# A change to a kernel

A Trainium2 kernel in raw Bass. Each change is traced through the code before it is run; then its result is given, and at the end why.

## The inputs

From the reference program:

~~~python
D_MODEL = 1024
BATCH = 1
SEQ = 512
DEPTH = 1
HEAD_DIM = 64
RWKV_WIDTH = D_MODEL // 2
RWKV_HEADS = RWKV_WIDTH // HEAD_DIM
ATTN_WIDTH = D_MODEL - RWKV_WIDTH
ATTN_HEADS = ATTN_WIDTH // HEAD_DIM
MIX_WIDTH = RWKV_WIDTH + ATTN_WIDTH
DECAY_RANK = 64
ICLR_RANK = 64
GATE_RANK = 128
RWKV_SPLITS = (RWKV_WIDTH, 2 * RWKV_WIDTH, 3 * RWKV_WIDTH, 3 * RWKV_WIDTH + DECAY_RANK, 3 * RWKV_WIDTH + DECAY_RANK + ICLR_RANK)
RWKV_COLS = 3 * RWKV_WIDTH + DECAY_RANK + ICLR_RANK + GATE_RANK
IN_COLS = RWKV_COLS + 3 * ATTN_WIDTH
DILATED_PATTERNS = ((128, 1), (512, 4), (2048, 16))
ROPE_THETA = 10000.0
PEER_HEADS = 8
PEER_N_KEYS = 128
PEER_N_EXPERTS = PEER_N_KEYS * PEER_N_KEYS
PEER_QUERY_DIM = 256
PEER_SUBKEY_DIM = PEER_QUERY_DIM // 2
PEER_TOPK = 16
PEER_TOKEN_BLOCK = 128
RMS_EPS = 1e-6
GN_EPS = 64e-5
kernel_name = 'hybrid_rwkv7_dilated_attn_peer'
_drawn_inputs = setup_inputs
def setup_inputs(seed: int = 0) -> dict:
    key = jax.random.key(seed)
    ks = jax.random.split(key, 22)
    L, D = DEPTH, D_MODEL
    f32 = jnp.float32
    def nrm(k, shape, scale):
        return jax.random.normal(k, shape, f32) * scale
    return {
        'x': nrm(ks[0], (BATCH, SEQ, D), 1.0),
        'norm_mix': 1.0 + nrm(ks[1], (L, D), 0.02),
        'w_in': nrm(ks[2], (L, D, IN_COLS), D ** -0.5),
        'rwkv_mu': jax.random.uniform(ks[3], (L, RWKV_COLS), f32),
        'rwkv_w0': jax.random.uniform(ks[4], (L, RWKV_WIDTH), f32, -6.0, -1.0),
        'rwkv_w_up': nrm(ks[5], (L, DECAY_RANK, RWKV_WIDTH), 0.1),
        'rwkv_a0': nrm(ks[6], (L, RWKV_WIDTH), 0.1),
        'rwkv_a_up': nrm(ks[7], (L, ICLR_RANK, RWKV_WIDTH), 0.5 * ICLR_RANK ** -0.5),
        'rwkv_g_up': nrm(ks[8], (L, GATE_RANK, RWKV_WIDTH), GATE_RANK ** -0.5),
        'rwkv_k_k': 0.85 + nrm(ks[9], (L, RWKV_WIDTH), 0.02),
        'rwkv_k_a': 1.0 + nrm(ks[10], (L, RWKV_WIDTH), 0.02),
        'rwkv_r_k': nrm(ks[11], (L, RWKV_HEADS, HEAD_DIM), 0.1),
        'rwkv_gn_w': 1.0 + nrm(ks[12], (L, RWKV_WIDTH), 0.02),
        'rwkv_gn_b': nrm(ks[13], (L, RWKV_WIDTH), 0.02),
        'w_out': nrm(ks[14], (L, MIX_WIDTH, D), MIX_WIDTH ** -0.5),
        'norm_ffn': 1.0 + nrm(ks[15], (L, D), 0.02),
        'peer_w_q': nrm(ks[16], (L, D, PEER_HEADS * PEER_QUERY_DIM), D ** -0.5),
        'peer_sub_keys': nrm(ks[17], (L, 2, PEER_N_KEYS, PEER_SUBKEY_DIM), PEER_SUBKEY_DIM ** -0.5),
        'peer_u': nrm(ks[18], (L, PEER_N_EXPERTS, D), D ** -0.5),
        'peer_v': nrm(ks[19], (L, PEER_N_EXPERTS, D), 0.5),
        'norm_final': 1.0 + nrm(ks[20], (D,), 0.02),
    }
def setup_inputs(seed=0):
    import zlib
    import numpy as np
    out = dict(_drawn_inputs(seed))
    spreads = {}
    factors = {}
    for name, (base, spread) in spreads.items():
        noise = np.random.default_rng([zlib.crc32(name.encode()), seed]).standard_normal(out[name].shape)
        drawn = base * np.exp(spread * noise) if base else spread * noise
        out[name] = jnp.asarray(drawn.astype(out[name].dtype))
    for name, factor in factors.items():
        out[name] = (out[name] * factor).astype(out[name].dtype)
    return out
~~~

## The kernel

This version passes the check below. Parts that the changes do not touch are left out, as marked.

~~~python
from contextlib import ExitStack
import concourse.bass as bass
import concourse.mybir as mybir
import numpy as np
F32 = mybir.dt.float32
F32R = mybir.dt.float32r
U32 = mybir.dt.uint32
ALU = mybir.AluOpType
ACT = mybir.ActivationFunctionType
AX = mybir.AxisListType.X
P = 128
D = 1024
# ... lines 13 to 15 left out
HD = 64
HP = 4
NHD = 2 * HP
C = 64
NCH = T // C
NRW = 14
NQK = 8
NV = 4
NWIN = NRW + NQK + NV
# ... lines 25 to 58 left out
def build_constants():
# ... lines 60 to 76 left out
        m = 1 << level
        put(f"level{level}", (s // (2 * m) == t // (2 * m)) & (s // m % 2 == 0) & (t // m % 2 == 1))
    put("eye", s == t)
    put("level0_t", (s // 2 == t // 2) & (s < t))
    put("block_ones", (r[:, None] // HD == r[None, :] // HD))
    put("ones", np.ones((P, P)))
    for j in range(HP):
        head = 2 * j + r // HD
        put(f"to_head{j}", head[:, None] == r[None, :] % (2 * HP))
        put(f"from_head{j}", r[:, None] == head[None, :])
    inv_freq = np.float32(10000.0) ** (-np.arange(0, HD, 2, dtype=np.float32) / np.float32(HD))
    ang = np.arange(T, dtype=np.float32)[None, :] * inv_freq[r % (HD // 2)][:, None]
    put("cos", np.cos(ang))
    put("sin", np.sin(ang) * np.where(r % HD < HD // 2, -1.0, 1.0)[:, None])
    cols = []
    for delta in range(TT - 1, -1, -1):
        dist = delta * P + r[:, None] - r[None, :]
        n = ((dist >= 0) & (dist <= 128)).astype(int)
        n += (dist >= 0) & (dist % 4 == 0)
        n += (dist >= 0) & (dist % 16 == 0)
        cols.append(np.where(n > 0, np.log(np.maximum(n, 1)), -1e30))
    put("attn_bias", np.concatenate(cols, axis=1))
    put("keep", np.tile((np.arange(T) % C != 0), (P, 1)))
    return np.concatenate(parts, axis=1)
build_constants()
NCONST = max(b for _, b in CONST_COLS.values())
NKEEP = CONST_COLS["row_starts"][1]
NSCAN = CONST_COLS["level0_t"][1]
PARAM_COLS = {}
_at = 0
for _name, _n in (("g_mix", KT), ("mu", NRW), ("w0", HP), ("a0", HP), ("k_k", HP), ("k_a", HP), ("r_k", HP),
                  ("gn_w", HP), ("gn_b", HP), ("g_ffn", KT)):
    PARAM_COLS[_name] = (_at, _at + _n)
    _at += _n
NPARAM = _at
class Steps:
    def __init__(self, eng, own, counts):
        self.eng, self.own, self.counts, self.last = eng, own, counts, None
    def do(self, ins, signal=None):
        sem = self.own if signal is None else signal
        ins.then_inc(sem, 1)
        self.counts[sem.name] = self.counts.get(sem.name, 0) + 1
        self.last = (sem, self.counts[sem.name])
    def settle(self):
        self.eng.wait_ge(*self.last)
class Shared:
    pass
def next_stage(nc, S):
    for s in S.cleared:
        nc.release_semaphore(s)
    for s in S.stage:
        nc.gpsimd.sem_clear(s)
    S.cleared, S.stage = S.stage, []
def bc(ap, axis, n):
    ap = ap.unsqueeze(axis)
    shape = list(ap.shape)
    shape[axis] = n
    return ap.to_broadcast(shape)
def three_pass(nc, out, w_hi, w_lo, m_hi, m_lo, first, last):
    nc.tensor.matmul(out, w_hi, m_hi, start=first, stop=False)
    nc.tensor.matmul(out, w_hi, m_lo, start=False, stop=False)
    return nc.tensor.matmul(out, w_lo, m_hi, start=False, stop=last)
def stay_warm(nc, S, bank, n):
    for _ in range(n):
        nc.tensor.matmul(S.ps[:, bank, 0:P], S.const("ident"), S.const("ident"), start=True, stop=True)
def project_and_attend(nc, S, dram):
    sem = S.sem
    with ExitStack() as ctx:
        def sb(name, shape, dt=F32):
            return ctx.enter_context(nc.sbuf_tensor(name, shape, dt))
        NS = HP * TT
        xt = sb("x_t", [P, KT, T])
        sq = S.qk
        rstd = sb("x_rstd", [P, T])
        rstd_col = sb("x_rstd_col", [P, TT])
        xn_hi = sb("xn_hi", [P, KT, T], F32R)
        xn_lo = sb("xn_lo", [P, KT, T], F32R)
        raw = sb("win_raw", [P, RAW, D])
        w_hi = sb("win_hi", [P, SPL, D], F32R)
        w_lo = sb("win_lo", [P, SPL, D], F32R)
        zb = sb("z_shift", [P, 2, T + 1])
        zd = sb("z_delta", [P, 2, T])
        tmp = sb("rope_tmp", [P, 2, T])
        rot = zd
        R3 = 3
        over_x = xt[:, :, :].rearrange("p k t -> p (k t)")
        sm = over_x[:, 0:R3 * 2 * T].rearrange("p (r e t) -> p r e t", r=R3, e=2)
        bias = over_x[:, R3 * 2 * T:R3 * 2 * T + T]
        small = over_x[:, (R3 * 2 + 1) * T:]
        mx, nmx, den, rden, nrm, to_head = (small[:, i * 2 * NS:(i + 1) * 2 * NS] for i in range(6))
        to_head = to_head.rearrange("p (j h) -> p j h", j=HP)
        ksq = over_x[:, 0:HP * T].rearrange("p (j t) -> p j t", j=HP)
        sums = over_x[0:NHD, HP * T:HP * T + T]
        a = CONST_COLS["cos"][0] - NSCAN
        probs = (S.gate[:, 1:3, :].rearrange("p a t -> p (a t)"), S.consts[:, a:a + 2 * T])
        pt = [x.rearrange("p (e j q) -> p e j q", e=2, j=TT) for x in probs]
        K, V, WA = S.zm[:, 4:8, :], S.zm[:, 8:12, :], S.zm[:, 12, :]
        NZ1 = 9
        NV0 = NZ1
        NQ0 = NV0 + NV
        NF0 = NQ0 + NQK
        EARLY_Z = list(range(4, 13))
        LATE_Z = [13, 0, 1, 2, 3]
        ORDER = (EARLY_Z + [NRW + NQK + i for i in range(NV)] +
                 [NRW + (i // 2 if i % 2 == 0 else HP + i // 2) for i in range(NQK)] + LATE_Z)
        NFILL = len(LATE_Z)
        UNITS = (8, 4, 2, 3, 2, 2, 3, 2, 2, 3, 2, 2, 3, 2)
        FILLED = [sum(UNITS[:i + 1]) // KT for i in range(len(UNITS))]
        AHEAD = 6
        SUM_AT = 4
        s_param, s_const, s_rest = sem("p_param"), sem("p_const"), sem("p_rest")
        s_rot, s_sin = [sem(f"p_rot{i}") for i in range(2)], sem("p_sin")
        s_sum = sem("p_sum")
        s_x = [sem(f"p_x{k}") for k in range(KT)]
        s_first = [sem(f"p_first{e}") for e in range(2)]
        s_raw = [sem(f"p_raw{i}") for i in range(RAW)]
        s_sq, s_ms, s_mean, s_rstd = sem("p_sq"), sem("p_ms"), sem("p_mean"), sem("p_rstd")
        s_xhi, s_xlo, s_col, s_colc = sem("p_xhi"), sem("p_xlo"), sem("p_col"), sem("p_colc")
        s_hi, s_lo, s_mm, s_out, s_zero = (sem("p_hi"), sem("p_lo"), sem("p_mm"), sem("p_out"),
                                           sem("p_zero"))
        s_z, s_vtok, s_roped = sem("p_z"), sem("p_vtok"), sem("p_roped")
        s_warm, s_hi_half, s_lo_half = sem("p_warm"), sem("p_hi_half"), sem("p_lo_half")
        s_sc, s_bias, s_neg, s_exp, s_prob = sem("a_sc"), sem("a_bias"), sem("a_neg"), sem("a_exp"), sem("a_prob")
        s_tr, s_pt, s_val, s_mix, s_wide = sem("a_tr"), sem("a_pt"), sem("a_val"), sem("a_mix"), sem("a_wide")
        s_vtr, s_vt, s_sums, s_rows, s_sumt = (sem("a_vtr"), sem("a_vt"), sem("a_sum"), sem("a_rows"),
                                               sem("a_sumt"))
        s_ksq, s_ssum, s_nrm, s_inv, s_invt, s_kki = (sem("a_ksq"), sem("a_ssum"), sem("a_nrm"), sem("a_inv"),
                                                      sem("a_invt"), sem("a_kki"))
        NWARM = 15
        halves = [slice(e * D // 2, (e + 1) * D // 2) for e in range(2)]
        block = ctx.enter_context(nc.Block())
        def z_bank(n):
            if n >= NF0:
                return 4 + (n - NF0) % 2
            return (0, 1, 2, 4, 5, 6)[n] if n < AHEAD else n % 3
        def taken(n):
            return n + 1 if n < NZ1 else n - NV + 1
        def bank_free(n):
            if n < AHEAD:
                return 0
            if n < NZ1:
                return n - 5
            if n < NQ0 + 3:
                return NZ1
            if n < NF0:
                return taken(n - 3)
            return taken(n - 2) if n >= NF0 + 2 else 0
        def qk_row(x):
            return x // 2 if x % 2 == 0 else HP + x // 2
        def halves_of_heads():
            return [(a * HD + e * HD // 2, a * HD + (1 - e) * HD // 2) for a in range(2) for e in range(2)]
        def turned_v(j, part):
            cp, hd = divmod(part, 2)
            turned = S.ps[:, 3, :].rearrange("p (q c) -> p q c", c=P)
            return (S.v_chunk[hd * C:(hd + 1) * C, :, j, :].rearrange("p (q e) i -> p q e i", e=2)[:, :, cp, :],
                    turned[cp * C:(cp + 1) * C, :, hd * HD:(hd + 1) * HD])
        def at(i):
            p, t = divmod(i, TT)
            return p, TT - 1 - t
        def width(i):
            return (at(i)[1] + 1) * P
        def both(x, i):
            return x[:, 2 * i:2 * i + 2]
        @block.sync
        def _(sp):
            def swap(x):
                sp.wait_ge(s_out, taken(NQ0 + x))
                if x >= 2:
                    sp.wait_ge(s_sin, x - 1)
                for to, frm in halves_of_heads():
                    sp.dma_start(rot[to:to + HD // 2, x % 2, :],
                                 S.qk[frm:frm + HD // 2, qk_row(x), :]).then_inc(s_rot[x % 2], 16)
            for n in range(NWIN):
                if n >= RAW:
                    sp.wait_ge(s_lo, n - RAW + 1)
                if n:
                    sp.dma_start(raw[:, n % RAW, :], dram["win_t"][ORDER[n]]).then_inc(s_raw[n % RAW], 16)
                else:
                    for k in range(KT):
                        sp.dma_start(xt[:, k, :], dram["x_t"][k]).then_inc(s_x[k], 16)
                if NQ0 + 4 <= n < NF0 + 4:
                    swap(n - NQ0 - 4)
                if n == 1:
                    sp.dma_start(S.consts_late[:, :], dram["consts"][:, 0:NKEEP]).then_inc(s_const, 16)
                    sp.dma_start(S.consts[:, :], dram["consts"][:, NSCAN:]).then_inc(s_const, 16)
                    sp.dma_start(S.consts_scan[:, :], dram["consts"][:, NKEEP:NSCAN]).then_inc(s_const, 16)
                if n == 3:
                    sp.dma_start(S.up[:, :, :], dram["up"]).then_inc(s_rest, 16)
                    sp.dma_start(S.g_final[:, :], dram["g_final"]).then_inc(s_rest, 16)
        @block.gpsimd
        def _(pool):
            st = Steps(pool, S.own_pool, S.counts)
            st.do(pool.memset(zb[:, :, 0:1], 0.0), s_zero)
            for k in range(1, KT):
                pool.wait_ge(s_sq, k + 1)
                if k > 1:
                    pool.wait_ge(s_sum, k - 1)
                st.do(pool.tensor_tensor(sq[:, 0, :], sq[:, 0, :], sq[:, k, :], ALU.add), s_sum)
            pool.wait_ge(s_const, 48)
            pool.wait_ge(s_xlo, KT)
            for j in range(HP):
                pool.wait_ge(s_z, j + 1)
                st.do(pool.tensor_scalar(to_head[:, j, :], S.const(f"to_head{j}")[:, 0:NHD], S.param("k_k", j),
                                         S.param("k_k", j), ALU.mult, ALU.mult), s_ksq)
                st.do(pool.tensor_tensor(ksq[:, j, :], K[:, j, :], K[:, j, :], ALU.mult), s_ksq)
        @block.scalar
        def _(act):
            st = Steps(act, S.own_act, S.counts)
            act.dma_start(S.params[:, :], dram["params"]).then_inc(s_param, 16)
            for e in range(2):
                act.dma_start(raw[:, 0, halves[e]], dram["win_t"][ORDER[0]][:, halves[e]]).then_inc(s_first[e], 16)
            def high_x(k):
                act.wait_ge(s_x[k], 16)
                st.do(act.activation(xn_hi[:, k, :], xt[:, k, :], ACT.Copy, scale=S.param("g_mix", k)), s_xhi)
            def high_first(e):
                act.wait_ge(s_first[e], 16)
                st.do(act.activation(w_hi[:, 0, halves[e]], raw[:, 0, halves[e]], ACT.Copy), (s_hi_half, s_hi)[e])
            def high(n):
                act.wait_ge(s_raw[n % RAW], 16 * ((n - (n % RAW == 0)) // RAW + 1))
                if n >= SPL:
                    act.wait_ge(s_mm, n - SPL + 1)
                st.do(act.activation(w_hi[:, n % SPL, :], raw[:, n % RAW, :], ACT.Copy), s_hi)
            def exps(i):
                act.wait_ge(s_neg, i + 1)
                for e in range(2):
                    n = 2 * i + e
                    st.do(act.activation(sm[:, i % R3, e, 0:width(i)], sm[:, i % R3, e, 0:width(i)], ACT.Exp,
                                         bias=nmx[:, n:n + 1], accum_out=den[:, n:n + 1]), s_exp)
            def take(i):
                t = at(i)[1]
                act.wait_ge(s_tr, i + 1)
                if i >= 2:
                    act.wait_ge(s_val, i - 1)
                st.do(act.activation(pt[i % 2][:, :, 0:t + 1, :],
                                     S.ps[:, 2:4, 0:width(i)].rearrange("p e (j q) -> p e j q", q=P), ACT.Copy),
                      s_pt)
            def pair(p):
                act.wait_ge(s_val, TT * (p + 1))
                st.do(act.activation(S.mixed[:, HP + p, :], S.ps[:, 6 + p % 2, :], ACT.Copy), s_mix)
            act.wait_ge(s_param, 16)
            for k in range(KT):
                high_x(k)
                if k in (0, 2):
                    high_first(k // 2)
            for n in range(1, NF0 + 3):
                high(n)
                if n == 1:
                    for k in range(KT):
                        st.do(act.activation(sq[:, k, :], xt[:, k, :], ACT.Square), s_sq)
                if n == SUM_AT + 1:
                    act.wait_ge(s_mean, 2)
                    st.do(act.activation(rstd[:, :], rstd[:, :], ACT.Sqrt), s_rstd)
                if n == NQ0 + 1:
                    act.wait_ge(s_z, NZ1)
                    st.do(act.activation(WA[0:HD, :], WA[0:HD, :], ACT.Tanh))
                if n == NQ0 + 2:
                    act.wait_ge(s_mm, NQ0)
                    act.wait_ge(s_colc, 1)
                    for t in range(TT):
                        st.do(act.activation(S.v_tok[:, t, :], S.ps[:, 4 + t, :], ACT.Copy,
                                             scale=rstd_col[:, t:t + 1]), s_vtok)
                if NQ0 + 2 <= n < NQ0 + 2 + HP:
                    j = n - NQ0 - 2
                    act.wait_ge(s_vtr, j + 1)
                    for part in range(4):
                        st.do(act.activation(*turned_v(j, part), ACT.Copy), s_vt)
            act.wait_ge(s_rest, 32)
            act.wait_ge(s_sums, 1)
            st.do(act.activation(nrm[:, :], nrm[:, :], ACT.Sqrt), s_nrm)
            for i in range(NS + 3):
                if i < NS:
                    exps(i)
                if i >= 2 and i - 2 < NS:
                    take(i - 2)
                if i >= TT + 3 and (i - 3) % TT == 0:
                    pair((i - 3) // TT - 1)
                for f in range(3, NFILL):
                    if i == FILLED.index(f - 2) + 1:
                        high(NF0 + f)
            pair(HP - 1)
        @block.vector
        def _(dve):
            st = Steps(dve, S.own_dve, S.counts)
            v = nc.vector
            def inverse_rms():
                dve.wait_ge(s_ms, 1)
                st.do(v.tensor_scalar(rstd[:, :], S.ps[:, 3, :], 1.0 / D, RMS_EPS, ALU.mult, ALU.add), s_mean)
                st.settle()
                st.do(v.reciprocal(rstd[:, :], rstd[:, :]), s_mean)
                dve.wait_ge(s_rstd, 1)
            def take(n):
                dve.wait_ge(s_mm, n + 1)
                if NQ0 <= n < NF0:
                    st.do(v.tensor_tensor(S.qk[:, qk_row(n - NQ0), :], S.ps[:, z_bank(n), :], rstd[:, :], ALU.mult),
                          s_out)
                    return
                z, z_prev = zb[:, n % 2, 1:T + 1], zb[:, n % 2, 0:T]
                row = ORDER[n]
                if n == 0:
                    dve.wait_ge(s_zero, 1)
                else:
                    st.settle()
                st.do(v.tensor_tensor(z, S.ps[:, z_bank(n), :], rstd[:, :], ALU.mult), s_out)
                st.settle()
                st.do(v.tensor_tensor(zd[:, n % 2, :], z_prev, z, ALU.subtract))
                st.settle()
                st.do(v.scalar_tensor_tensor(S.zm[:, row, :], zd[:, n % 2, :], S.param("mu", row), z, ALU.mult,
                                             ALU.add), s_z)
            def rope(x):
                m = qk_row(x)
                dve.wait_ge(s_rot[x % 2], 64 * (x // 2 + 1))
                st.do(v.tensor_tensor(tmp[:, x % 2, :], rot[:, x % 2, :], S.const("sin"), ALU.mult), s_sin)
                st.do(v.tensor_tensor(S.qk[:, m, :], S.qk[:, m, :], S.const("cos"), ALU.mult))
                st.settle()
                st.do(v.tensor_tensor(S.qk[:, m, :], S.qk[:, m, :], tmp[:, x % 2, :], ALU.add), s_roped)
            def low_x(k):
                dve.wait_ge(s_xhi, k + 1)
                st.do(v.scalar_tensor_tensor(xn_lo[:, k, :], xt[:, k, :], S.param("g_mix", k),
                                             xn_hi[:, k, :].bitcast(F32), ALU.mult, ALU.subtract), s_xlo)
            def low_first(e):
                dve.wait_ge((s_hi_half, s_hi)[e], 1)
                st.do(v.tensor_tensor(w_lo[:, 0, halves[e]], raw[:, 0, halves[e]],
                                      w_hi[:, 0, halves[e]].bitcast(F32), ALU.subtract), (s_lo_half, s_lo)[e])
            def low(n):
                dve.wait_ge(s_hi, n + 1)
                st.do(v.tensor_tensor(w_lo[:, n % SPL, :], raw[:, n % RAW, :], w_hi[:, n % SPL, :].bitcast(F32),
                                      ALU.subtract), s_lo)
            def taken_after(n):
                if n in (5, 6, 7, 8):
                    return ((1, 2), (3,), (4, 5), (6, 7))[n - 5]
                return (n - 1,) if n == NZ1 or NQ0 < n <= NF0 else ()
            st.do(v.memset(zd[:, 0, 0:P], 0.0), s_warm)
            for k in range(KT):
# ... lines 410 to 416 stand in the diff
                    st.do(v.tensor_scalar(bias, S.const("attn_bias"), HD ** 0.5, None, ALU.mult), s_wide)
                if n == NF0 - 2:
                    dve.wait_ge(s_ssum, 1)
                    st.do(v.tensor_copy(sums, S.ps[0:NHD, 3, :]), s_rows)
                if n == NF0:
                    dve.wait_ge(s_sumt, 1)
                    st.do(v.tensor_copy(nrm[:, :], S.ps[:, 3, 0:TT * NHD]), s_sums)
                if n == SUM_AT:
                    inverse_rms()
                    take(0)
                for m in taken_after(n):
                    take(m)
                if n == SUM_AT + 4:
# ... lines 430 to 436 stand in the diff
                w = i - 1
                if i < NS:
                    n, t = width(i), at(i)[1]
                    if i >= R3:
                        dve.wait_ge(s_tr, i - R3 + 1)
                    for e in range(2):
                        dve.wait_ge(s_sc, 2 * i + e + 1)
                        st.do(v.tensor_tensor_reduce(sm[:, i % R3, e, 0:n], S.ps[:, e, 0:n],
                                                     bias[:, (TT - 1 - t) * P:], HD ** -0.5, LOWEST, ALU.add, ALU.max,
# ... lines 446 to 451 stand in the diff
                    st.settle()
                    for e in range(2):
                        x = sm[:, w % R3, e, 0:width(w)]
                        st.do(v.tensor_scalar(x, x, rden[:, 2 * w + e:2 * w + e + 1], None, ALU.mult), s_prob)
                if i == 2:
                    dve.wait_ge(s_nrm, 1)
                    st.do(v.tensor_scalar(nrm[:, :], nrm[:, :], 1e-12, None, ALU.max))
                    st.settle()
                    st.do(v.reciprocal(nrm[:, :], nrm[:, :]), s_inv)
                if i == 4:
                    dve.wait_ge(s_invt, 1)
                    st.do(v.tensor_copy(S.kk_inv[:, :], S.ps[0:NHD, 7, :]), s_kki)
                for f in range(NFILL):
                    if i == FILLED.index(f + 1) + 1:
                        take(NF0 + f)
                    if f >= 3 and i == FILLED.index(f - 2) + 2:
                        low(NF0 + f)
        @block.tensor
        def _(pe):
            def tile_k(n, k):
                w = slice(k * P, (k + 1) * P)
                return three_pass(nc, S.ps[:, z_bank(n), :], w_hi[:, n % SPL, w], w_lo[:, n % SPL, w],
                                  xn_hi[:, k, :], xn_lo[:, k, :], k == 0, k == KT - 1)
            def square_sum():
                pe.wait_ge(s_const, 48)
                pe.wait_ge(s_sum, KT - 1)
                nc.tensor.matmul(S.ps[:, 3, :], S.const("ones"), sq[:, 0, :], start=True, stop=True).then_inc(s_ms, 1)
            def inverse_rms_by_token():
                pe.wait_ge(s_rstd, 1)
                for t in range(TT):
                    last = nc.tensor.transpose(S.ps[:, 3, t * P:(t + 1) * P], rstd[:, t * P:(t + 1) * P],
                                               S.const("ident"))
                last.then_inc(s_col, 1)
            def turn_v(j):
                pe.wait_ge(*((s_vt, 4 * j) if j else (s_colc, 1)))
                pe.wait_ge(s_z, HP + j + 1)
                for q in range(TT):
                    last = nc.tensor.transpose(S.ps[:, 3, q * P:(q + 1) * P], V[:, j, q * P:(q + 1) * P],
                                               S.const("ident"))
                last.then_inc(s_vtr, 1)
            def key_square_sums():
                pe.wait_ge(s_ksq, 2 * HP)
                pe.wait_ge(s_vt, 4 * HP)
                for j in range(HP):
                    last = nc.tensor.matmul(S.ps[0:NHD, 3, :], to_head[:, j, :], ksq[:, j, :], start=j == 0,
                                            stop=j == HP - 1)
                last.then_inc(s_ssum, 1)
            def turn_sums():
                pe.wait_ge(s_rows, 1)
                for q in range(TT):
                    last = nc.tensor.transpose(S.ps[:, 3, q * NHD:(q + 1) * NHD], sums[:, q * P:(q + 1) * P],
                                               S.const("ident")[0:NHD, 0:NHD])
                last.then_inc(s_sumt, 1)
            def turn_norms():
                pe.wait_ge(s_inv, 1)
                pe.wait_ge(s_vtok, TT)
                for q in range(TT):
                    last = nc.tensor.transpose(S.ps[0:NHD, 7, q * P:(q + 1) * P], nrm[:, q * NHD:(q + 1) * NHD],
                                               S.const("ident"))
                last.then_inc(s_invt, 1)
            def scores(i):
                p, t = at(i)
                if t == TT - 1:
# ... lines 515 to 521 stand in the diff
                pe.wait_ge(s_prob, 2 * (i + 1))
                pe.wait_ge(*((s_pt, i) if i else (s_sums, 1)))
                for e in range(2):
                    for j in range(at(i)[1] + 1):
                        last = nc.tensor.transpose(S.ps[:, 2 + e, j * P:(j + 1) * P],
                                                   sm[:, i % R3, e, j * P:(j + 1) * P], S.const("ident"))
                last.then_inc(s_tr, 1)
            def values(i):
                p, t = at(i)
                pe.wait_ge(s_pt, i + 1)
                if t == TT - 1:
                    if p == 0:
                        pe.wait_ge(s_vtok, TT)
                    elif p == 1:
                        pe.wait_ge(s_kki, 1)
                    else:
                        pe.wait_ge(s_mix, p - 1)
                for j in range(t + 1):
                    for e in range(2):
                        h = 2 * p + e
                        last = nc.tensor.matmul(S.ps[HD * e:HD * e + HD, 6 + p % 2, t * P:(t + 1) * P],
                                                S.v_tok[:, j, h * HD:(h + 1) * HD], pt[i % 2][:, e, j, :],
                                                start=j == 0, stop=j == t)
                last.then_inc(s_val, 1)
            pe.wait_ge(s_warm, 1)
            for i in range(NWARM):
                nc.tensor.matmul(S.ps[:, 7, 0:P], zd[:, 0, 0:P], zd[:, 0, 0:P], start=True, stop=True)
            for n in range(NF0):
                if n == SUM_AT + 3:
                    inverse_rms_by_token()
                if NQ0 <= n < NQ0 + HP:
                    turn_v(n - NQ0)
                if n == NQ0 + HP:
                    key_square_sums()
                if n == NF0 - 2:
                    turn_sums()
                pe.wait_ge(*((s_lo, n + 1) if n else (s_lo_half, 1)))
                if NV0 <= n < NQ0:
                    kk = n - NV0
                    if kk == 0:
                        pe.wait_ge(s_out, AHEAD)
                    for t in range(TT):
                        x = slice(t * P, (t + 1) * P)
                        for j in range(2):
                            k, w = 2 * kk + j, slice(j * T, (j + 1) * T)
                            last = three_pass(nc, S.ps[:, 4 + t, :], xn_hi[:, k, x], xn_lo[:, k, x],
                                              w_hi[:, n % SPL, w], w_lo[:, n % SPL, w], k == 0, k == KT - 1)
                else:
                    if bank_free(n):
                        pe.wait_ge(s_out, bank_free(n))
                    for k in range(KT):
                        if n == 0 and k == KT // 2:
                            pe.wait_ge(s_lo, 1)
                        if n == 3 and k == 2:
                            square_sum()
                        if n == 0:
                            pe.wait_ge(s_xlo, k + 1)
                        last = tile_k(n, k)
                last.then_inc(s_mm, 1)
            unit = 0
            for i in range(NS + 3):
                def fill(count):
                    nonlocal unit
                    for _ in range(count):
                        f, k = divmod(unit, KT)
                        n = NF0 + f
                        if k == 0:
                            pe.wait_ge(s_lo, n + 1)
                            if f < 2:
                                pe.wait_ge(s_vtok, TT)
                            else:
                                pe.wait_ge(s_out, bank_free(n))
                        last = tile_k(n, k)
                        if k == KT - 1:
                            last.then_inc(s_mm, 1)
                        unit += 1
                share = UNITS[i] if i < len(UNITS) else 0
                if i < NS:
                    scores(i)
                fill(share - share // 2)
# ... lines 602 to 612 left out
    after = S.after[:, :, x].rearrange("p j (n t) -> p j n t", t=C)
# ... lines 614 to 632 left out
def prepare(nc, S, dram):
    sem = S.sem
    with ExitStack() as ctx:
# ... lines 636 to 647 left out
        def _(pe):
            for j in range(HP):
                w = slice(j * P, (j + 1) * P)
                nc.tensor.matmul(S.ps[:, j, :], S.up[0:HD, 0, w], WA[0:HD, :], start=True, stop=True).then_inc(s_up, 1)
                nc.tensor.matmul(S.ps[:, HP + j, :], S.up[HD:P, 1, w], WA[HD:P, :], start=True,
                                 stop=True).then_inc(s_up, 1)
            for j in range(HP):
                pe.wait_ge(s_act, 2 * j + 1)
                nc.tensor.matmul(S.ps[:, j, :], S.const(f"from_head{j}")[0:NHD, :], S.kk_inv[:, :], start=True,
# ... lines 657 to 680 left out
        def _(pool):
# ... lines 682 to 684 left out
            for j in range(HP):
                st.do(pool.tensor_scalar(S.rk_ones[:, j, :], S.const("block_ones"), S.param("r_k", j), None, ALU.mult))
        @block.vector
        def _(dve):
            st = Steps(dve, S.own_dve, S.counts)
            v = nc.vector
            def running_sum(j):
                dve.wait_ge(s_act, 2 * j + 1)
                st.do(v.tensor_tensor_scan(cum[:, j, :], S.const("keep"), sw[:, j, :], 0.0, ALU.mult, ALU.add), s_cum)
# ... lines 694 to 716 left out
def norm_step(S, dve, v, st, step, half):
# ... lines 718 to 721 left out
    if step == 0:
        st.do(v.tensor_reduce(mean, y, AX, ALU.add))
        st.settle()
        st.do(v.tensor_scalar(mean, mean, 1.0 / HD, None, ALU.mult))
    elif step == 1:
        st.do(v.tensor_tensor(y, y, bc(mean, 2, HD), ALU.subtract))
    elif step == 2:
        st.do(v.tensor_tensor(sq, y, y, ALU.mult))
    elif step == 3:
        st.do(v.tensor_reduce(var, sq, AX, ALU.add))
        st.settle()
        st.do(v.tensor_scalar(var, var, 1.0 / HD, GN_EPS, ALU.mult, ALU.add))
        st.settle()
        st.do(v.reciprocal(var, var), S.y_var_ready)
    else:
        dve.wait_ge(S.y_std_ready, half + 1)
        st.do(v.tensor_tensor(y, y, bc(var, 2, HD), ALU.mult), S.y_normed)
def scan(nc, S, dram):
    sem = S.sem
    with ExitStack() as ctx:
        def sb(name, shape, dt=F32):
            return ctx.enter_context(nc.sbuf_tensor(name, shape, dt))
        HC = NCH // 2
        HW = C // 2
# ... lines 746 to 752 left out
        early = sb("v_products", [P, HC, 3, HP, HD])
        late = S.decays[:, :, :, :].rearrange("p w j t -> p (w j t)")[:, 0:HC * 3 * HP * HD].rearrange(
# ... lines 755 to 762 left out
        S.y_sq = S.k_new[:, 0:2, :].rearrange("p a (g i) -> p (a g) i", i=HD)
# ... lines 764 to 782 left out
        eye = S.const("eye")
# ... lines 784 to 802 left out
        def _(pool):
# ... lines 804 to 806 left out
            def level_mask(half, level, c):
# ... lines 808 to 811 left out
                st.do(pool.tensor_tensor(l_level(half, level)[:, c], lt[:, c],
                                         bc(bc(S.const(f"level{level + 1}"), 1, HP), 1, c.stop - c.start), ALU.mult),
# ... lines 814 to 1000 left out
        def _(dve):
            st = Steps(dve, S.own_dve, S.counts)
            v = nc.vector
            def masked(dst, bank, w, mask, signal):
                src = S.ps[:, bank, :].rearrange("p (j w t) -> p j w t", j=HP, w=2)[:, :, w, :]
                st.do(v.tensor_tensor(dst, src, bc(S.const(mask), 1, HP), ALU.mult), signal)
# ... lines 1007 to 1020 left out
            def inverses(half):
# ... lines 1022 to 1028 left out
                for level in range(NL):
                    n = HC * (half * NL + level)
                    m = 2 << level
                    for c in range(HC):
                        dve.wait_ge(s_y, n + c + 1)
                        if level == NL - 1:
                            to = tt[:, half * HC + c, :, HW:C]
                            st.do(v.tensor_tensor(to, to, cut(level_bank(half, c), FULL, C)[:, :, HW:C], ALU.add), s_yadd)
                        else:
                            to = tc[:, c].rearrange("p j (b w m) -> p j b w m", w=2, m=m)[:, :, :, 0, :]
                            term = cut(level_bank(half, c), FULL, C)[:, :, 0:HW]
                            st.do(v.tensor_tensor(to, to, term.rearrange("p j (b m) -> p j b m", m=m), ALU.add), s_yadd)
# ... lines 1041 to 1054 left out
            def chain(ch, beside):
# ... lines 1056 to 1062 left out
                st.do(v.tensor_tensor(pre, pre, bc(S.pc[:, :, ch], 2, HD), ALU.mult))
# ... lines 1064 to 1091 left out
def finish(nc, S, dram):
# ... lines 1093 to 1095 left out
    with ExitStack() as ctx:
        def sb(name, shape, dt=F32):
            return ctx.enter_context(nc.sbuf_tensor(name, shape, dt))
        M = S.mixed
# ... lines 1100 to 1116 left out
        def turned(q, a, pp, h):
            src = S.ps[:, 6 + a, :].rearrange("p (c h t) -> p c h t", c=4, h=2)
            return (M[h * HD:(h + 1) * HD, 2 * a + pp, q * 256:(q + 1) * 256].rearrange("p (c t) -> p c t", t=C),
                    src[pp * HD:(pp + 1) * HD, :, h, :])
# ... lines 1121 to 1133 left out
        def _(act):
# ... lines 1135 to 1140 left out
            def take_first(a):
                act.wait_ge(s_tr, a + 1)
                for pp in range(2):
                    for h in range(2):
                        to, src = turned(0, a, pp, h)
                        st.do(act.activation(to, src, ACT.Copy), S.y_taken)
# ... lines 1147 to 1158 left out
            for pp in range(2):
                for h in range(2):
                    to, src = turned(1, 0, pp, h)
                    st.do(act.activation(to, src, ACT.Copy), s_back)
# ... lines 1163 to 1204 left out
        def _(dve):
# ... lines 1206 to 1224 left out
            S.y_sq = S.zm[:, 8:10, :].rearrange("p a (g i) -> p (a g) i", i=HD)
# ... lines 1226 to 1281 left out
            def low(t):
                for half in range(2):
                    low_half(t, half)
# ... lines 1285 to 1290 left out
            low(0)
            add(2)
            low(1)
# ... lines 1294 to 1299 left out
            low(GT)
        @block.tensor
        def _(pe):
            def first_turn(q):
                pe.wait_ge(S.y_normed, q + 1)
                for a in range(2):
                    if q:
                        pe.wait_ge(S.y_taken, 4 * (a + 1))
                    for c in range(4):
                        last = nc.tensor.transpose(
                            S.ps[:, 6 + a, c * P:(c + 1) * P],
                            S.y_chunk[:, 4 * q + c, 2 * a:2 * a + 2, :].rearrange("p j i -> p (j i)"),
                            S.const("ident"))
# ... lines 1313 to 1326 left out
            def transposes(t):
                pe.wait_ge(s_sc, t + 1)
                for k in range(KT):
                    last = nc.tensor.transpose(tile_bank(t, k // 4)[:, k % 4, :], xs[:, t, k * P:(k + 1) * P],
                                               S.const("ident"))
# ... lines 1332 to 1373 left out
def route(nc, S, dram):
# ... lines 1375 to 1382 left out
    with ExitStack() as ctx:
# ... lines 1384 to 1408 left out
        tab = S.mixed[:, 0:3, :].rearrange("p w (t k) -> p w t k", k=PH * TOPK)
# ... lines 1410 to 1414 left out
        s_sub, s_e, s_eq, s_mul, s_keys, s_tr, s_out = (
# ... lines 1416 to 1446 left out
        def _(act):
# ... lines 1448 to 1472 left out
            for i in range(NW + 2):
# ... lines 1474 to 1485 left out
                if i == NW - 1:
                    for e, w in enumerate((2, 1)):
                        act.wait_ge(s_tr, e + 1)
                        st.do(act.activation(S.tab[:, w, 0:TD], S.ps[:, 5 + w, 0:TD], ACT.Copy), s_out)
                if i == NW:
                    act.wait_ge(s_tr, 3)
                    st.do(act.activation(S.tab[:, 0, 0:TD], S.ps[:, 5, 0:TD], ACT.Copy), s_out)
# ... lines 1493 to 1500 left out
        def _(pe):
# ... lines 1502 to 1513 left out
            def turn_table(w):
                pe.wait_ge(s_keys, (2 * NM + 1, 2 * NM, 2 * NM - 1)[w])
                for t in range(GT):
                    last = nc.tensor.transpose(S.ps[:, 5 + w, t * P:(t + 1) * P], tab[:, w, t, :], S.const("ident"))
# ... lines 1518 to 1541 left out
        def _(dve):
# ... lines 1543 to 1545 left out
            def mark(m):
# ... lines 1547 to 1552 left out
                starts, p_ = bc(S.const("row_starts"), 1, TH * TOPK), bc(posf[:, 0, :], 2, TOPK)
# ... lines 1554 to 1568 left out
                st.do(v.tensor_tensor(wide[1][:, :, :], bc(S.const("iota")[:, 0:TOPK], 1, TH * TOPK),
# ... lines 1570 to 1640 left out
def experts(nc, S, dram):
# ... lines 1642 to 1653 left out
    with ExitStack() as ctx:
# ... lines 1655 to 1658 left out
        ahead = S.mixed[:, 0:HR, 0:TD]
# ... lines 1660 to 1662 left out
        minus_row = S.mixed[:, 4, :]
# ... lines 1664 to 1689 left out
        s_ss, s_norm, s_root, s_sc, s_out = sem("e_ss"), sem("e_norm"), sem("e_root"), sem("e_sc"), sem("e_out")
# ... lines 1691 to 1720 left out
        def _(sp):
# ... lines 1722 to 1766 left out
            for i, t in enumerate((GT, *range(GT))):
                for d in range(2):
                    w = slice(d * T, (d + 1) * T)
                    sp.wait_ge(s_sc, 2 * i + d + 1)
                    sp.dma_start(dram["out"][t * P:(t + 1) * P, w], S.h[:, t, w]).then_inc(s_out, 16)
            sp.wait_ge(s_out, 32 * TT)
# ... lines 1773 to 1796 left out
        def _(act):
# ... lines 1798 to 1802 left out
            def mark_rows(r):
                if r >= R:
                    act.wait_ge(s_used, r - R + 1)
                for q in range(Q):
                    act.activation(rows[r % R][:, q, :], S.const("iota"), ACT.Abs,
# ... lines 1808 to 1893 left out
        def _(dve):
# ... lines 1895 to 1901 left out
            def one_hot(r):
                if r >= R:
                    dve.wait_ge(s_used, r - R + 1)
                for q in range(Q):
                    tok = r * Q + q
                    v.tensor_scalar(cols[r % R][:, q, :], S.const("iota"), tab[:, 1, tok:tok + 1],
                                    tab[:, 2, tok:tok + 1], ALU.is_equal, ALU.mult).then_inc(s_cols, 1)
                if not by_act(r):
                    v.tensor_tensor(rows[r % R][:, :, :], bc(S.const("iota"), 1, Q),
# ... lines 1911 to 2054 left out
def build(nc, dram):
    with ExitStack() as ctx:
        def sb(name, shape, dt=F32):
            return ctx.enter_context(nc.sbuf_tensor(name, shape, dt))
        S = Shared()
        S.counts = {}
        S.stage, S.cleared = [], []
# ... lines 2062 to 2064 left out
        S.sem = lambda name: ctx.enter_context(nc.semaphore(name))
        S.wq_in = [S.sem(f"q_raw{i}") for i in range(RQ)]
        S.y_var_ready, S.y_std_ready, S.y_normed, S.y_taken = (S.sem("n_var"), S.sem("n_std"), S.sem("n_y"),
                                                               S.sem("n_taken"))
        S.wout_in = [S.sem(f"m_raw{i}") for i in range(HP)]
        S.route_stored = [S.sem(f"q_ahead{i}") for i in range(3)]
        S.own_dve, S.own_act, S.own_pool = S.sem("own_dve"), S.sem("own_act"), S.sem("own_pool")
        S.sem = stage_sem
        S.ps = ctx.enter_context(nc.psum_tensor("ps", [P, 8, 512], F32))
        S.consts_late = sb("consts_late", [P, NKEEP])
        S.params = sb("params", [P, NPARAM])
        S.g_final = sb("g_final", [P, D])
        def const(name):
            a, b = CONST_COLS[name]
            if b <= NKEEP:
                return S.consts_late[:, a:b]
            return S.consts_scan[:, a - NKEEP:b - NKEEP] if b <= NSCAN else S.consts[:, a - NSCAN:b - NSCAN]
        S.const = const
        S.param = lambda name, j: S.params[:, PARAM_COLS[name][0] + j:PARAM_COLS[name][0] + j + 1]
        S.param_all = lambda name: S.params[:, PARAM_COLS[name][0]:PARAM_COLS[name][1]]
        with ExitStack() as front:
            def sf(name, shape, dt=F32):
                return front.enter_context(nc.sbuf_tensor(name, shape, dt))
            S.mixed = sf("mixed", [P, KT, T])
            S.tab = S.mixed[:, 5:8, :]
# ... lines 2090 to 2094 left out
            S.v_chunk = S.mixed[:, 0:HP, :].rearrange("p a t -> p (a t)").rearrange("p (n j i) -> p n j i", n=NCH, j=HP)
# ... lines 2096 to 2100 left out
            with ExitStack() as rwkv:
# ... lines 2102 to 2104 left out
                    S.consts = until_scan.enter_context(nc.sbuf_tensor("consts", [P, NCONST - NSCAN], F32))
# ... lines 2106 to 2109 left out
                with ExitStack() as attn:
                    S.qk = attn.enter_context(nc.sbuf_tensor("qk", [P, NQK, T], F32))
# ... lines 2112 to 2114 left out
                with ExitStack() as chunks:
# ... lines 2116 to 2128 left out
                    S.y_chunk = S.zm[:, 4:8, :].rearrange("p a (b j i) -> p (a b) j i", b=2, i=HD)
# ... lines 2130 to 2146 left out
def kernel(**inputs):
# ... lines 2148 to 2153 left out
    cols = (NRW + NQK) * P
    win_cols = w_in[:, :cols].reshape(KT, P, NRW + NQK, P).transpose(2, 1, 0, 3).reshape(NRW + NQK, P, D)
# ... lines 2156 to 2162 left out
    none = np.zeros((HD, T), np.float32)
# ... lines 2164 to 2192 left out
~~~

## The check

Each version is built for the chip and then run in the instruction-level simulator with its race detector on. The run must end, and the outputs must be finite and agree with the reference within bounds. A version can fail by a data race, a semaphore race, a deadlock, NaN or inf, wrong values, a read of memory that it has not written, or a refusal by the build. The simulator fills memory that was never written with NaN and refuses most reads of bytes that still belong to an earlier tile.

## Change 1, to the kernel above

~~~diff
--- before.py
+++ after.py
@@ -410,7 +410,7 @@
                 low_x(k)
                 if k in (0, 2):
                     low_first(k // 2)
-            for n in range(1, NF0 + 3):
+            for n in range(1, NF0 + 2):
                 low(n)
                 if n == NV0 + 1:
                     dve.wait_ge(s_sq, KT)
@@ -430,7 +430,7 @@
                     dve.wait_ge(s_col, 1)
                     st.do(v.tensor_copy(rstd_col[:, :], S.ps[:, 3, :].rearrange("p (t x) -> p t x", x=P)[:, :, 0]),
                           s_colc)
-                if NQ0 + 2 <= n < NQ0 + 2 + NQK:
+                if NQ0 + 2 <= n < NF0:
                     rope(n - 2 - NQ0)
             dve.wait_ge(s_wide, 1)
             for i in range(NS + 1):
@@ -446,6 +446,10 @@
                                                      mx[:, 2 * i + e:2 * i + e + 1]), s_bias)
                     dve.wait_ge(s_bias, 2 * i + 2)
                     st.do(v.tensor_scalar(both(nmx, i), both(mx, i), -1.0, None, ALU.mult), s_neg)
+                if i == 0:
+                    low(NF0 + 2)
+                    rope(NQK - 2)
+                    rope(NQK - 1)
                 if w >= 0:
                     dve.wait_ge(s_exp, 2 * w + 2)
                     st.do(v.reciprocal(both(rden, w), both(den, w)))
@@ -515,7 +519,7 @@
                     pe.wait_ge(s_roped, 2 * p + 2)
                 for e in range(2):
                     h = slice(e * HD, (e + 1) * HD)
-                    pe.wait_ge(*((s_bias, 2 * (i - 1) + e + 1) if i else (s_out, taken(NF0 - 1))))
+                    pe.wait_ge(*((s_bias, 2 * (i - 1) + e + 1) if i else (s_out, taken(NF0 - 3 + e))))
                     nc.tensor.matmul(S.ps[:, e, 0:width(i)], S.qk[h, p, t * P:(t + 1) * P],
                                      S.qk[h, HP + p, 0:width(i)], start=True, stop=True).then_inc(s_sc, 1)
             def turn(i):
~~~

### Trace

1. The diff by hunk.
 - DVE window loop: bound NF0 + 3 becomes NF0 + 2, so `low(23)` leaves the loop (s_hi, s_lo, raw, w_hi, w_lo).
 - DVE rope guard: `NQ0 + 2 <= n < NF0`, so ropes 6 and 7 leave it (s_rot, s_sin, s_roped, qk rows 3 and 7, zd, tmp).
 - DVE attention loop, i == 0: low(23), rope(6), rope(7) are inserted after the s_neg instruction.
 - PE `scores(0)`: s_out wait `taken(NF0 - 1)` becomes `taken(NF0 - 3 + e)`; banks 0 and 1.

2. Numbers: KT 8, TT 4, NQ0 13, NF0 21, NWIN 26. The loop now runs n = 1..22: low(1..22), and ropes x = n - 15 for n = 15..20, giving x = 0..5. With the insertion, every low through 23 and every rope 0..7 occurs once, in order. low(24) comes at i = 2 and low(25) at i = 5, so the s_lo counts keep their meaning. The copies at n = 19 and n = 21 and take(20) at n = 21 stay inside the loop.

3. Are banks 0 and 1 free for scores(0)? `z_bank(n)` is n % 3 for these windows: 18 in bank 0, 19 in bank 1, 20 in bank 2. taken(18) = 15 and taken(19) = 16. The s_out count is 9 after takes 0..8, 10 after take(13), 15 after take(18), 16 after take(19). Each wait matches the last reader of its bank. Only DVE increments s_out, in take order, so 15 cannot come from another increment.

4. Bank 2 lost the PE wait for 17. Can `turn(0)` write it while take(20) still reads? turn(0) waits `s_prob` 2, produced by DVE at i = 1. Before that, rope(7) waits s_rot[1] for 256, and swap(7) on SP waits `taken(NQ0 + 7)` = 17. The chain take(20), s_out 17, DMA, s_rot, DVE, s_prob, PE orders them by semaphores. Bank 3 still has the s_sums wait.

5. Does window 21 need the lost wait? It writes bank 4, guarded by s_vtok 4; window 22 uses bank 5 likewise. Window 23 waits s_out for taken(21) = 18. No other late bank relied on 17.

6. Operands of scores(0): qk rows 0 and 4, written by rope(0) and rope(1). The wait is s_roped 2. Pair p = 3 waits for 8, at i = 12, long after rope(7).

7. Could low(23) inside i = 0 close a cycle? It waits s_hi 24 from high(23), which ACT still issues in its loop before exps(0). high(23) waits s_mm 24 - SPL; SPL's value is left out. With SPL = 2 it needs 22, so window 21 must finish. PE does eight units at i = 0: fill(4) is printed, the other half stands in left-out lines. Those units need s_lo 22 and s_vtok only, and both come before. With a larger SPL the need is weaker. The i = 0 reduce needs s_sc 2, which PE gives before filling. s_neg is issued before low(23), so exps(0) is not held. No cycle shows.

8. Can ropes 6 and 7 starve? swap(6) is at SP n = 23 and swap(7) at n = 24, waiting s_sin 5 and 6; ropes 0..5 gave 6. SP n = 24 first waits s_lo 25 - RAW. RAW is left out, but the old order had only s_lo 23 before rope(7), and that version passes; now 24 has been reached. Rope(6) waits for 256 on s_rot[0], four swaps of 64. Satisfied.

9. Buffers whose use now extends later. rot is zd; take(21) rewrites zd[1] at i = 1 (FILLED[0] = 1), behind rope(7) and its settles. cos and sin share bytes with `probs[1]`; ACT writes that in take(1) after s_tr 2, hence s_prob 4, hence DVE i = 2. Rope(7) settles its cos multiply before its add, so the tables are read by then. raw slot 23 is reloaded only after s_lo 24 or a later window. w_lo[23 % SPL] is protected through s_hi, which followed s_mm.

10. Neighbours on DVE: rope(6) uses tmp[0], row 3; rope(7) uses tmp[1], row 7, with no shared bytes. Inside each, the settle before the add remains. The s_exp wait at i = 1 is an explicit wait and does not use `st.last`, which low and rope altered. sm slot 0 overlies ksq, whose PE reader was waited on through s_ssum at n = 19.

11. Weighing: windows, ropes and counts are all conserved, and no cycle appears. The riskiest new access is turn(0) into bank 2 without the direct wait, closed by swap(7)'s wait on s_out 17 ahead of rope(7). Next is rope's later read of the cosine table, closed by s_prob and s_tr. The remaining doubt lies in the unprinted fill lines and SPL. The forecast is a pass.

Verdict before the run: it passes the check (chance of passing: 90 in 100).

### Result

The version passed the check. It also gave the right result on a Trainium2 chip.

## Why change 1 passed

A near version failed with a data race:

~~~text
RaceCondition: Single-core race (core 0)
READ(consts) without proper synchronization with prior op WRITE(consts) which is Activation instruction #78, but this READ is only synchronized with Activation instructions through #77.
Prior Instruction I-347 : ACT Activation wait:S[a_tr]>=2 out=[dt.float32@consts_set+1280:[[3328, 128], [512, 2], [1, 384]]] in=[dt.float32@ps_set+1024:[[4096, 128], [512, 2], [1, 384]], 0, 1, 0] func=ActivationFunctionType.Copy  update:S[a_pt]++1
[cut]
~~~

From that version to this one:

~~~diff
--- before.py
+++ after.py
@@ -158,5 +158,5 @@
         zd = sb("z_delta", [P, 2, T])
         tmp = sb("rope_tmp", [P, 2, T])
-        rot = [zd[:, x % 2, :] for x in range(NQK - 2)] + [S.mixed[:, x, :] for x in range(NQK - 2, NQK)]
+        rot = zd
         R3 = 3
         over_x = xt[:, :, :].rearrange("p k t -> p (k t)")
@@ -245,5 +245,5 @@
                     sp.wait_ge(s_sin, x - 1)
                 for to, frm in halves_of_heads():
-                    sp.dma_start(rot[x][to:to + HD // 2, :],
+                    sp.dma_start(rot[to:to + HD // 2, x % 2, :],
                                  S.qk[frm:frm + HD // 2, qk_row(x), :]).then_inc(s_rot[x % 2], 16)
             for n in range(NWIN):
@@ -386,5 +386,5 @@
                 m = qk_row(x)
                 dve.wait_ge(s_rot[x % 2], 64 * (x // 2 + 1))
-                st.do(v.tensor_tensor(tmp[:, x % 2, :], rot[x], S.const("sin"), ALU.mult), s_sin)
+                st.do(v.tensor_tensor(tmp[:, x % 2, :], rot[:, x % 2, :], S.const("sin"), ALU.mult), s_sin)
                 st.do(v.tensor_tensor(S.qk[:, m, :], S.qk[:, m, :], S.const("cos"), ALU.mult))
                 st.settle()
@@ -449,4 +449,6 @@
                 if i == 0:
                     low(NF0 + 2)
+                    rope(NQK - 2)
+                    rope(NQK - 1)
                 if w >= 0:
                     dve.wait_ge(s_exp, 2 * w + 2)
@@ -464,6 +466,4 @@
                     dve.wait_ge(s_invt, 1)
                     st.do(v.tensor_copy(S.kk_inv[:, :], S.ps[0:NHD, 7, :]), s_kki)
-                if i in (4, 5):
-                    rope(NQK - 6 + i)
                 for f in range(NFILL):
                     if i == FILLED.index(f + 1) + 1:
~~~

The weak point is the table that the moved ropes read. `probs` places its second buffer on `S.consts[:, a:a + 2 * T]`, the cosine and sine columns, and the ACT `take(1)` overwrites them. In this version `rope(NQK - 2)` and `rope(NQK - 1)` stand at i = 0. `take(1)` needs `s_tr` 2, `turn(1)` needs `s_prob` 4, and DVE gives that only at i = 2, after both ropes. Rope(7) also settles its cosine multiply before its add.

The near version ran these ropes at i = 4 and 5. Its message shows the write: `a_tr` >= 2, source banks 2 and 3, 384 columns, which is width(1) = 3 * 128, so it is `take(1)`. The reader is not named; likely it is rope(6) at i = 4. There DVE has waited `s_exp` 8, the end of exps(3), and `take(1)` is the next ACT instruction. That fits #77 and #78. Even with an added wait the tables would hold probabilities; that was not run.

The deciding rule comes from the code's aliasing and the message: a read of shared bytes must be ordered before their overwrite. Before the change the ropes ended inside the window loop, ahead of every `s_prob`.

The trace in hindsight. The forecast was right. Step 9 decided it: it found that cos and sin share bytes with `probs[1]` and traced take(1), `s_tr` 2, `s_prob` 4, DVE i = 2. Step 11 ranked that second, behind the bank 2 write, although the near version's race lay in the tables. The bank 2 chain holds: `s_out` 17, swap(7), 256 on `s_rot[1]`, rope(7), then `s_prob` 2. The recount agrees: NF0 21, ropes 0..5 in the loop, low(24) at i = 2, low(25) at i = 5.

Steps 7 and 8 rested on left-out values of SPL and RAW, and step 7 on the unseen second half of the fill. The passing run settles that no deadlock arises there.

To carry over. When work is moved later into a pipelined loop, check each table it reads for a second name over the same bytes, and trace whether the first overwrite under that name depends on an instruction issued after the moved read.
